# A change to a kernel

A Trainium2 kernel in raw Bass. Each change is traced through the code before it is run; then its result is given, and at the end why.

## The inputs

From the reference program:

~~~python
D_MODEL = 1024
BATCH = 1
SEQ = 512
DEPTH = 1
CHUNK = 64
N_FOX_HEADS = 8
N_SB_HEADS = 8
HEAD_DIM = D_MODEL // (N_FOX_HEADS + N_SB_HEADS)
FOX_WIDTH = N_FOX_HEADS * HEAD_DIM
SB_WIDTH = N_SB_HEADS * HEAD_DIM
MIX_WIDTH = FOX_WIDTH + SB_WIDTH
PROJ_DIM = 3 * FOX_WIDTH + N_FOX_HEADS + 3 * SB_WIDTH
Q_BLOCK = 128
N_EXPERTS = 32
TOP_K = 4
D_FF = D_MODEL
SWIGLU_LIMIT = 7.0
SWIGLU_ALPHA = 1.702
MOE_BLOCK = 128
RMS_EPS = 1e-5
kernel_name = "hymba_fox_stickbreaking_moe_block"
_drawn_inputs = setup_inputs
def setup_inputs(seed: int = 0) -> dict:
    key = jax.random.key(seed)
    ks = jax.random.split(key, 16)
    nrm = jax.random.normal
    L = DEPTH
    x = nrm(ks[0], (BATCH, SEQ, D_MODEL), jnp.float32)
    norm1_g = 1.0 + 0.02 * nrm(ks[1], (L, D_MODEL), jnp.float32)
    w_in = nrm(ks[2], (L, D_MODEL, PROJ_DIM), jnp.float32) * D_MODEL ** -0.5
    b_f = jnp.linspace(1.0, 5.0, N_FOX_HEADS, dtype=jnp.float32)[None, :] + 0.1 * nrm(ks[3], (L, N_FOX_HEADS), jnp.float32)
    g_fox = 1.0 + 0.02 * nrm(ks[4], (L, FOX_WIDTH), jnp.float32)
    g_sb = 1.0 + 0.02 * nrm(ks[5], (L, SB_WIDTH), jnp.float32)
    w_out = nrm(ks[6], (L, MIX_WIDTH, D_MODEL), jnp.float32) * MIX_WIDTH ** -0.5
    norm2_g = 1.0 + 0.02 * nrm(ks[7], (L, D_MODEL), jnp.float32)
    w_router = nrm(ks[8], (L, D_MODEL, N_EXPERTS), jnp.float32) * D_MODEL ** -0.5
    b_router = 0.01 * nrm(ks[9], (L, N_EXPERTS), jnp.float32)
    w1 = nrm(ks[10], (L, N_EXPERTS, D_MODEL, 2 * D_FF), jnp.float32) * D_MODEL ** -0.5
    b1 = 0.01 * nrm(ks[11], (L, N_EXPERTS, 2 * D_FF), jnp.float32)
    w2 = nrm(ks[12], (L, N_EXPERTS, D_FF, D_MODEL), jnp.float32) * D_FF ** -0.5
    b2 = 0.01 * nrm(ks[13], (L, N_EXPERTS, D_MODEL), jnp.float32)
    norm_f_g = 1.0 + 0.02 * nrm(ks[14], (D_MODEL,), jnp.float32)
    return {"x": x, "norm1_g": norm1_g, "w_in": w_in, "b_f": b_f, "g_fox": g_fox,
            "g_sb": g_sb, "w_out": w_out, "norm2_g": norm2_g, "w_router": w_router,
            "b_router": b_router, "w1": w1, "b1": b1, "w2": w2, "b2": b2,
            "norm_f_g": norm_f_g}
def setup_inputs(seed=0):
    import zlib
    import numpy as np
    out = dict(_drawn_inputs(seed))
    spreads = {}
    factors = {'b1': 8.0, 'b2': 8.0, 'norm_f_g': 2.876}
    for name, (base, spread) in spreads.items():
        noise = np.random.default_rng([zlib.crc32(name.encode()), seed]).standard_normal(out[name].shape)
        drawn = base * np.exp(spread * noise) if base else spread * noise
        out[name] = __import__('jax').numpy.asarray(drawn.astype(out[name].dtype))
    for name, factor in factors.items():
        out[name] = (out[name] * factor).astype(out[name].dtype)
    return out
~~~

## The kernel

This version passes the check below. Parts that the changes do not touch are left out, as marked.

~~~python
import concourse.bass as bass
from concourse import mybir
from contextlib import ExitStack
F32 = mybir.dt.float32
F32R = mybir.dt.float32r
BF16 = mybir.dt.bfloat16
I32 = mybir.dt.int32
U32 = mybir.dt.uint32
ACT = mybir.ActivationFunctionType
ALU = mybir.AluOpType
AX = mybir.AxisListType
P = 128
D = 1024
KT = D // P
S = 512
TT = S // P
# ... lines 17 to 19 left out
E = 32
TOPK = 4
EPS = 1e-5
LIMIT = 7.0
ALPHA = 1.702
MASKED = -1e30
BANK = 512
SLOT = 2048
SLOTS = 12
PIECE = 1024
STAGES = 4
# ... lines 31 to 34 left out
ITEMS = E + OVER
# ... lines 36 to 38 left out
W_IN_PIECES, W_OUT_PIECES = TILES, KT
MOE0 = W_IN_PIECES + W_OUT_PIECES
OPROJ_PIECES = W_OUT_PIECES
W1P, W2P = 2 * KT, KT
# ... lines 43 to 76 left out
def build(nc, x, norm1_g, w_in, b_f, g_fox, g_sb, w_out, norm2_g, w_router, b_router, w1, b1, w2, b2,
# ... lines 78 to 82 left out
    with ExitStack() as ctx:
        def sb(name, shape, dt=F32):
            return ctx.enter_context(nc.sbuf_tensor(name, shape, dt))
        def sem(name):
            return ctx.enter_context(nc.semaphore(name))
        tn_d = nc.dram_tensor("tn_scratch", (S, D), F32, kind="Internal").ap()
        x2_d = nc.dram_tensor("x2_scratch", (S, D), F32, kind="Internal").ap()
        ring = sb("ring", [P, SLOTS * SLOT])
        ring_at = nc.sbuf_base - 4 * SLOTS * SLOT
        stage_hi = sb("stage_hi", [P, STAGES, PIECE], F32R)
# ... lines 93 to 95 left out
        qk = sb("qk", [P, 16, S])
        qk_at = nc.sbuf_base - 4 * 16 * S
        room = sb("room", [P, 2560])
        room_at = nc.sbuf_base - 4 * 2560
        identF = sb("identF", [P, P])
# ... lines 101 to 106 left out
        before = sb("before", [P, P], BF16)
# ... lines 108 to 112 left out
        wtab = sb("wtab", [P, ITEMS])
        seltab = sb("seltab", [P, ITEMS])
# ... lines 115 to 119 left out
        def over(name, shape, dt, at):
            return nc.alloc_sbuf_tensor_at(name, shape, dt, offset=at)[:]
        def in_slot(name, shape, dt, z, first=0):
            return over(name, shape, dt, ring_at + 4 * (z * SLOT + first))
# ... lines 124 to 129 left out
        aT_hi = act_hi[:, D:2 * D].rearrange("p (k s) -> p k s", k=KT)
        aT_lo = act_lo[:, D:2 * D].rearrange("p (k s) -> p k s", k=KT)
        def slot(z):
            return ring[:, z * SLOT:(z + 1) * SLOT]
# ... lines 134 to 158 left out
        v_lo = over("v_lo", [P, 2, TT, P], F32R, qk_at + 20480)
        vT = over("vT", [P, S], F32, qk_at + 24576)
        c_all = over("c_all", [P, S], F32R, qk_at + 26624)
        sel8 = over("sel8", [P, NH, P], F32R, qk_at + 28672)
        pbuf = over("pbuf", [P, 2, 2, BANK], F32, room_at)
        tri_raw = over("tri_raw", [P, P], F32, room_at)
# ... lines 165 to 173 stand in the diff
        x2 = [ring[:, 10 * SLOT + t * D:10 * SLOT + (t + 1) * D] for t in range(TT)]
        tn = [qk2[:, i, :] for i in (0, 1, 4, 5)]
        tT = [slot(6 + h).rearrange("p (k t) -> p k t", k=4) for h in range(2)]
        ohslot = over("ohslot", [P, 16, P], F32R, qk_at + 16 * S)
        over_slot = over("over_slot", [P, 16, P], F32R, qk_at + 32 * S)
        pay_at = qk_at + 48 * S + 4 * 1208
        pays = [over("pay01", [P, 8, 3, E], F32R, pay_at), in_slot("pay2", [P, 4, 3, E], F32R, 8, 1632),
                over("pay3", [P, 4, 3, E], F32R, pay_at)]
        over_pay = over("over_pay", [P, 16, 3, WIDE], F32R, pay_at)
# ... lines 183 to 191 stand in the diff
        glu = qk2[:, 1, :]
        lin = qk2[:, 2, :]
        sig = qk2[:, 3, :]
        yout = qk2[:, 4, :]
        gfb = qk2[:, 5, :]
        rt = qk[:, 12:16, :].rearrange("p a t -> p (a t)")
        sq_out = qk2[:, 3, :]
        def part(o, n):
            return rt[:, o:o + n]
        oh = part(0, 512).rearrange("p (a e) -> p a e", e=E)
        lg = part(512, 128)
        w4 = part(640, 16)
# ... lines 204 to 210 left out
        jm = part(788, 16)
        oba_k = part(804, 16)
        nov = part(820, 32)
        incl = part(852, 32)
        oba = part(884, 32)
        w_lo = part(916, 16)
        pick = part(952, 256).rearrange("p (a e) -> p a e", e=E)
        none = part(1976, 16)
        eidx = part(1992, OVER)
        zpair = [ctx.enter_context(nc.psum_tensor(f"zpair{i}", [P, 2, BANK], F32)) for i in range(2)]
        bank = [zpair[i // 2][:, i % 2, :] for i in range(4)]
        bank += [ctx.enter_context(nc.psum_tensor(f"bank{i}", [P, BANK], F32))[:] for i in range(4, 8)]
        obank = bank[6:8]
        fbank = [bank[i] for i in (0, 1, 4, 5, 2, 3, 6, 7)]
        pos_bank = [fbank[1], fbank[5], fbank[7]]
        ss1, rs1, r1 = cols[:, 0:4], cols[:, 4:8], cols[:, 8:12]
# ... lines 227 to 242 left out
        full = [sem(f"slot{z}_full") for z in range(SLOTS)]
        x_in = [sem(f"x_in{t}") for t in range(TT)]
        g1_in, vec_in, wrt_in = sem("g1_in"), sem("vec_in"), sem("wrt_in")
        g2_in, bias_in, gf_in = sem("g2_in"), sem("bias_in"), sem("gf_in")
        consts = sem("consts")
        split_hi, split_lo = sem("split_hi"), sem("split_lo")
        used = sem("pieces_used")
        h_sq, h_rs, h_norm, h_turned, h_hi, h_lo = (sem(n) for n in ("h_sq", "h_rs", "h_norm", "h_turned", "h_hi", "h_lo"))
        proj_hi, proj_lo, vt_copied, v_turned = (sem(n) for n in ("proj_hi", "proj_lo", "vt_copied", "v_turned"))
        f_split, f_mm, f_steps, c_split = sem("f_split"), sem("f_mm"), sem("f_steps"), sem("c_split")
        scored, neg_ready, p_ready, ps_ready = sem("scored"), sem("neg_ready"), sem("p_ready"), sem("ps_ready")
        pt_turned, pt_hi_r, pt_lo_r, pvf_done = sem("pt_turned"), sem("pt_hi_ready"), sem("pt_lo_ready"), sem("pvf_done")
        absz, e_ready, ln_ready, sp_raw, sp_ready = (sem(n) for n in ("absz", "e_ready", "ln_ready", "sp_raw", "sp_ready"))
        loga_ready, a_ready, av_hi_r, av_lo_r, pvs_done = (sem(n) for n in ("loga_ready", "a_ready", "av_hi_ready", "av_lo_ready", "pvs_done"))
        mix_hi, mix_sq, mix_lo, sq_added = sem("mix_hi"), sem("mix_sq"), sem("mix_lo"), sem("sq_added")
        tri_ready = sem("tri_ready")
        ssm_done, oproj, x2_add = sem("ssm_done"), sem("oproj"), sem("x2_add")
        sq_summed = sem("sq_summed")
        rsm_ready, ms_read = sem("rsm_ready"), sem("ms_read")
        x2_in, x2_sq, x2_rs, tn_ready = [sem(f"x2_in{h}") for h in range(2)], sem("x2_sq"), sem("x2_rs"), sem("tn_ready")
        r2_ready = sem("r2_ready")
        x2_out, tn_out = sem("x2_out"), sem("tn_out")
        x2_turned, tT_copied, logits_done, x2_gained = (sem(n) for n in ("x2_turned", "tT_copied", "logits_done", "x2_gained"))
        wrg_ready, lg_mm = sem("wrg_ready"), sem("lg_mm")
        exp_in, exp_out, onehots, pos_mm, counted = (sem(n) for n in ("exp_in", "exp_out", "onehots", "pos_mm", "counted"))
        w_ready, pay_ready, slots_ready, tab_mm, tables, wt_copied = (sem(n) for n in ("w_ready", "pay_ready", "slots_ready", "tab_mm", "tables", "wt_copied"))
# ... lines 269 to 277 stand in the diff
        fin_sq, fin_rs, fin_ready, out_done = (sem(n) for n in ("fin_sq", "fin_rs", "fin_ready", "out_done"))
        fin_in = [sem(f"fin_in{t}") for t in range(TT)]
        steps = {n: sem(n + "_steps") for n in ("pool", "dve")}
        count = {n: 0 for n in steps}
# ... lines 282 to 284 left out
        def link(eng, name, ins):
            count[name] += 1
            ins.then_inc(steps[name], 1)
# ... lines 288 to 290 left out
        def piece_ap(g):
            raw = slot(w_slot(piece_load(g)))
            if g < TILES:
                half = g // 3 % 2
# ... lines 295 to 304 left out
        class Run:
# ... lines 306 to 309 left out
            def split(self, r, j):
                return r * SPLIT + (self.split0 - W2P + j + 1)
# ... lines 312 to 323 left out
        def _(sp):
# ... lines 325 to 342 left out
            def load_w1(e, k, z):
                sp.dma_start(slot(z), w1_d[e, k]).then_inc(full[z], 16)
            for t in range(TT):
                if t % 2 == 0:
                    sp.wait_ge(split_lo, W_IN_PIECES + 2 + t)
                sp.dma_start(x2[t], x_d[t * P:(t + 1) * P, :]).then_inc(x2_in[t // 2], 16)
            sp.wait_ge(split_lo, W_IN_PIECES + 6)
            sp.dma_start(wrt, w_router_d.rearrange("(k p) e -> p k e", p=P)).then_inc(wrt_in, 16)
            sp.dma_start(brb, b_router[0:1, :].partition_broadcast(P)).then_inc(wrt_in, 16)
            sp.dma_start(g2b, norm2_g[0:1, :].partition_broadcast(P)).then_inc(g2_in, 16)
# ... lines 353 to 359 stand in the diff
            sp.wait_ge(ssm_done, 2)
            load_w1(0, 3, moe_slot(3))
            def load_body(e_w1, e_w2, c, waits):
                z = (c + 8) % SLOTS
                if waits is not None:
                    sp.wait_ge(*waits)
                if c < KT:
                    src = w1_d[e_w1, c] if isinstance(e_w1, int) else \
                        w1_d[bass.ds(e_w1, 1), c].rearrange("e p n -> p (e n)")
                    sp.dma_start(slot(z), src).then_inc(full[z], 16)
                else:
                    k = 2 * (c - KT)
                    src = w2_d[e_w2, k:k + 2].rearrange("k p n -> p k n") if isinstance(e_w2, int) else \
                        w2_d[bass.ds(e_w2, 1), k:k + 2].rearrange("e k p n -> p (e k) n")
                    sp.dma_start(slot(z).rearrange("p (k n) -> p k n", k=2), src).then_inc(full[z], 16)
# ... lines 375 to 381 stand in the diff
            sp.wait_ge(logits_done, 1)
            sp.wait_ge(gathered, 16)
            for c in (6, 7):
# ... lines 385 to 394 stand in the diff
            with sp.Fori(2, E) as t:
                for c in range(SLOTS):
                    load_body(t, t - 1, c, MAIN.freed(t - 1, c))
            for c in range(KT, SLOTS):
# ... lines 399 to 406 left out
            with sp.If(n_over > 0):
# ... lines 408 to 411 left out
                for c in range(KT):
                    z = moe_slot(c)
                    sp.wait_ge(*MAIN.freed(E - 1, c + 4))
                    sp.dma_start(slot(z), w1_d[bass.ds(e0, 1), c].rearrange("e p n -> p (e n)")).then_inc(full[z], 16)
# ... lines 416 to 430 left out
            for t in range(TT):
                sp.dma_start(total(t), x2_d[t * P:(t + 1) * P, :]).then_inc(fin_in[t], 16)
# ... lines 433 to 436 left out
            sp.wait_ge(tn_out, 16 * TT)
        @block.gpsimd
        def _(pool):
# ... lines 440 to 449 left out
            def constant(ins):
                made[0] += 1
                ins.then_inc(consts, 1)
# ... lines 453 to 500 left out
            def scatter(i):
# ... lines 502 to 506 left out
                nc.gpsimd.indirect_dma_start(out=x2_d[:, :], out_offset=bass.IndirectOffsetOnAxis(ap=sidx[:, 0:1], axis=0),
                                             in_=yout, in_offset=None, bounds_check=bound, oob_is_err=False,
                                             compute_op=ALU.add).then_inc(scattered, 16)
                pool.wait_ge(scattered, i * 16 + 16)
                pool.sem_inc(yout_free, 1)
            def gained(t):
                pool.wait_ge(x2_add, 2 * TT + 2 * t + 2)
                nc.gpsimd.tensor_tensor(tn[t], x2[t], g2b, ALU.mult).then_inc(x2_gained, 1)
            def payload(g):
# ... lines 516 to 520 left out
                for c, values in enumerate((row1, w_hi.bitcast(F32), w_lo)):
                    ins = nc.gpsimd.tensor_tensor(pays[g][:, :, c, :], oh[:, a:a + n], values[:, a:a + n].unsqueeze(2).to_broadcast([P, n, E]), ALU.mult)
                ins.then_inc(pay_ready, 1)
# ... lines 524 to 528 left out
            gained(3)
            payload(1)
            payload(2)
            pool.wait_ge(tn_out, 16 * TT)
            nc.gpsimd.memset(gath, 0.0).then_inc(gath_zero, 1)
# ... lines 534 to 541 stand in the diff
            def summed(x):
                for n in (16, 8, 4, 2, 1):
                    step(nc.gpsimd.tensor_tensor(x[:, :, 0:n], x[:, :, 0:n], x[:, :, n:2 * n], ALU.add))
            step(nc.gpsimd.tensor_tensor(over_oba, oh, oba.unsqueeze(1).to_broadcast([P, 16, E]), ALU.mult))
            summed(over_oba)
            step(nc.gpsimd.tensor_tensor(oba_k, over_oba[:, :, 0], jm, ALU.add))
# ... lines 548 to 553 left out
            pool.wait_ge(x2_out, 16 * TT)
# ... lines 555 to 572 left out
        def _(act):
            def hi(dst, src, wait_full, wait_used):
                if wait_full is not None:
                    act.wait_ge(*wait_full)
                if wait_used is not None:
                    act.wait_ge(used, wait_used)
                nc.scalar.copy(dst, src).then_inc(split_hi, 1)
# ... lines 580 to 585 left out
            def h_scale(t):
# ... lines 587 to 589 left out
                nc.scalar.activation(rs1[:, t:t + 1], ss1[:, t:t + 1], ACT.Ln, scale=1.0 / D, bias=epsc).then_inc(h_sq, 1)
# ... lines 591 to 608 left out
            def proj_evac(tile):
                p, r = divmod(tile, 3)
                b = bank[4 + (tile + (tile >= F_AT)) % 2]
                act.wait_ge(used, tile + 1)
                if r == 2:
                    if p:
                        act.wait_ge(v_turned, p)
                    nc.scalar.copy(vT[:], b).then_inc(vt_copied, 1)
# ... lines 617 to 621 left out
            def v_evac(p):
# ... lines 623 to 626 left out
                nc.scalar.copy(v_hi[:, p % 2], b.rearrange("p (t d) -> p t d", t=TT)).then_inc(proj_hi, 1)
# ... lines 628 to 648 left out
            def fox_exp(s):
# ... lines 650 to 656 left out
                for m in range(2):
                    ins = nc.scalar.activation(pbuf[:, b, m, 0:n], zpair[b][:, m, 0:n], ACT.Exp,
                                               bias=negmax[:, 2 * b + m:2 * b + m + 1],
                                               accum_out=rsum[:, 2 * b + m:2 * b + m + 1])
                ins.then_inc(p_ready, 1)
# ... lines 662 to 670 left out
            def mix_evac(kind, c):
                hi_t = stick_hi if kind else fox_hi
                act.wait_ge(*((pvs_done, TT * (c + 1)) if kind else (pvf_done, c + 1)))
                for m in range(2):
                    half = slice(64 * m, 64 * m + 64)
                    nc.scalar.activation(hi_t[half, c, :], obank[m][half, :], ACT.Copy,
                                         scale=gmix[half, 4 * kind + c:4 * kind + c + 1]).then_inc(mix_hi, 1)
# ... lines 678 to 681 left out
                for m in range(2):
                    half = slice(64 * m, 64 * m + 64)
                    dst = sq_new if c else sq_sum[kind]
                    nc.scalar.activation(dst[half, :], obank[m][half, :], ACT.Square).then_inc(mix_sq, 1)
# ... lines 686 to 696 left out
            nc.scalar.copy(wf_hi[:].rearrange("p k (g c) -> p k g c", g=4)[:, :, :, 0:NH],
                           wfraw[:].unsqueeze(2).to_broadcast([P, KT, 4, NH])).then_inc(f_split, 1)
# ... lines 699 to 709 left out
            for s in range(STEPS + 1):
# ... lines 711 to 726 left out
                    forget_gate()
                if s == STICK + 3:
                    scale_of_norm(1)
                if TT < s < STICK + TT and s % TT == 1:
# ... lines 731 to 739 stand in the diff
            def squares_of(t):
                act.wait_ge(x2_add, 2 * TT + 2 * t + 2)
                nc.scalar.activation(sq_out, x2[t], ACT.Square, accum_out=ss2[:, t:t + 1]).then_inc(x2_sq, 1)
            def root(t):
                act.wait_ge(x2_sq, t + 1)
                nc.scalar.activation(rs2[:, t:t + 1], ss2[:, t:t + 1], ACT.Ln, scale=1.0 / D, bias=epsc).then_inc(x2_rs, 1)
                act.wait_ge(x2_rs, t + 1)
                nc.scalar.activation(r2[:, t:t + 1], rs2[:, t:t + 1], ACT.Exp, scale=-0.5).then_inc(r2_ready, 1)
            def normal(t):
                act.wait_ge(x2_gained, t + 1)
# ... lines 750 to 768 left out
            squares_of(3)
            turned(6)
            turned(7)
            root(3)
# ... lines 773 to 781 stand in the diff
                   (full[z], turns) if h == 0 else None, used_at)
            def x_evac(t):
                act.wait_ge(x_turned, t + 1)
                nc.scalar.copy(xT_hi[:, 0:4, :], bank[6][:].rearrange("p (k t) -> p k t", k=4)).then_inc(xT_hi_r, 1)
                nc.scalar.copy(xT_hi[:, 4:8, :], bank[7][:].rearrange("p (k t) -> p k t", k=4)).then_inc(xT_hi_r, 1)
            def a_evac(t):
                act.wait_ge(a_turned, t + 1)
                for h in range(2):
                    nc.scalar.copy(aT_hi[:, 4 * h:4 * h + 4, :], bank[6 + h][:].rearrange("p (k t) -> p k t", k=4)).then_inc(aT_hi_r, 1)
            def gate(t):
                act.wait_ge(clipped, 2 * t + 1)
                wait(act, act_made, t)
                nc.scalar.activation(sig, glu, ACT.Gelu_apprx_sigmoid).then_inc(sig_done, 1)
            def y_evac(t, used_at):
                act.wait_ge(used, used_at)
                act.wait_ge(yout_free, t + 1)
                act.wait_ge(weight_ready, t + 1)
                for h in range(2):
                    ins = nc.scalar.activation(yout[:, h * BANK:(h + 1) * BANK], bank[4 + h][:], ACT.Copy,
                                               scale=wcol[:])
                ins.then_inc(y_ready, 1)
            def run_items(run):
                q0, n, b, T0 = run.first, run.n, run.base, run.turn0
                ub = b - OPROJ_PIECES
                def turns(z, k):
# ... lines 807 to 813 stand in the diff
                    else:
                        hi_moe(j, z, turns(z, T0 + 1), ub + j - STAGES + 1)
                gate(q0)
                x_evac(q0 + 1)
                if b == MOE0:
                    act.wait_ge(over_copied, 1)
                    nc.scalar.copy(wtab[:, E:ITEMS], bank[5][:, P + WIDE:P + WIDE + OVER]).then_inc(over_copied, 1)
# ... lines 821 to 852 left out
            for t in range(TT):
# ... lines 854 to 856 left out
                nc.scalar.activation(rs3[:, t:t + 1], ss3[:, t:t + 1], ACT.Sqrt, scale=1.0 / D, bias=epsc).then_inc(fin_rs, 1)
        @block.vector
        def _(dve):
            def chained(ins):
                link(dve, "dve", ins)
            def loose(ins):
                count["dve"] += 1
                ins.then_inc(steps["dve"], 1)
            def lo(dst, src, hi_ap, g1):
                dve.wait_ge(split_hi, g1)
                nc.vector.tensor_tensor(dst, src, hi_ap.bitcast(F32), ALU.subtract).then_inc(split_lo, 1)
# ... lines 868 to 870 left out
            def h_scaled(t):
                dve.wait_ge(h_rs, t + 1)
                nc.vector.scalar_tensor_tensor(out=xs[t], in0=xs[t], scalar=r1[:, t:t + 1], in1=g1b,
                                               op0=ALU.mult, op1=ALU.mult).then_inc(h_norm, 1)
            def h_rest(j):
# ... lines 876 to 878 left out
                nc.vector.tensor_tensor(hT_lo[a], bank[j].rearrange("p (k t) -> p k t", k=4),
                                        hT_hi[a].bitcast(F32), ALU.subtract).then_inc(h_lo, 1)
# ... lines 881 to 891 left out
            def proj_lo_part(tile):
# ... lines 893 to 895 left out
                if r == 2:
                    if p >= 2:
                        dve.wait_ge(*((pvs_done, TT * (p - 1)) if p < 6 else (pvf_done, p - 5)))
                    nc.vector.tensor_tensor(v_lo[:, p % 2], b.rearrange("p (t d) -> p t d", t=TT),
                                            v_hi[:, p % 2].bitcast(F32), ALU.subtract).then_inc(proj_lo, 1)
# ... lines 901 to 904 left out
                nc.vector.scalar_tensor_tensor(out=l[:, p % 2, :], in0=b, scalar=1.0 if r else HD ** -0.5,
                                               in1=h[:, p % 2, :].bitcast(F32), op0=ALU.mult, op1=ALU.subtract).then_inc(proj_lo, 1)
            def forget_gate(part):
                if part == 0:
                    dve.wait_ge(f_mm, 1)
                    nc.vector.tensor_scalar(f_sum[:], bank[5], bfc, None, ALU.add).then_inc(f_steps, 1)
                    dve.wait_ge(f_steps, 1)
                    nc.vector.scalar_tensor_tensor(out=f_neg[:], in0=f_sum[:], scalar=-1.0, in1=f_sum[:], op0=ALU.mult, op1=ALU.min).then_inc(f_steps, 1)
# ... lines 913 to 916 left out
                else:
                    nc.vector.tensor_copy(c_all[:], f_sum[:]).then_inc(c_split, 1)
                    dve.wait_ge(c_split, 1)
                    for g in (1, 3):
                        r = slice(32 * g, 32 * g + 32)
                        ins = nc.vector.tensor_tensor(c_all[r, :], f_sum[r, :], c_all[r, :].bitcast(F32), ALU.subtract)
# ... lines 923 to 953 left out
            def fox_scale(s):
# ... lines 955 to 957 left out
                for m in range(2):
                    ins = nc.vector.tensor_scalar(pbuf[:, b, m, 0:n], pbuf[:, b, m, 0:n],
# ... lines 960 to 967 left out
            def mix_lo_part(kind, c):
                hi_t, lo_t = (stick_hi, stick_lo) if kind else (fox_hi, fox_lo)
                done = 2 * (4 * (1 - kind) + c)
                for m in range(2):
                    half = slice(64 * m, 64 * m + 64)
# ... lines 973 to 976 left out
                if c:
                    if c > 1:
                        dve.wait_ge(sq_added, 3 * (1 - kind) + c - 1)
                    ins = nc.vector.tensor_tensor(sq_sum[kind][:], sq_sum[kind][:], sq_new[:], ALU.add).then_inc(sq_added, 1)
# ... lines 981 to 1051 left out
            nc.vector.tensor_tensor(wrg, wrt, g2col.unsqueeze(2).to_broadcast([P, KT, E]), ALU.mult).then_inc(wrg_ready, 1)
# ... lines 1053 to 1055 left out
            def lists(g):
# ... lines 1057 to 1072 left out
                nc.vector.tensor_tensor(w4[:, a].rearrange("p (t k) -> p t k", k=TOPK), v84[:, :, 0:TOPK],
                                        v84[:, :, 0:1].to_broadcast([P, n, TOPK]), ALU.subtract).then_inc(exp_in, 1)
# ... lines 1075 to 1078 left out
                with nc.allow_low_precision(reason="the sum of at most one 1 and zeros is exact"):
                    nc.vector.tensor_reduce(chosen[:, ts[0] * E:(ts[0] + n) * E].rearrange("p (t e) -> p t e", e=E),
                                            oh[:, a].rearrange("p (t k) e -> p t e k", k=TOPK), AX.X, ALU.add).then_inc(onehots, 1)
            def softmax(g):
# ... lines 1083 to 1091 left out
                nc.vector.tensor_tensor(w_lo[:, a], w4[:, a], w_hi[:, a].bitcast(F32), ALU.subtract).then_inc(w_ready, 1)
            def slots(g):
# ... lines 1094 to 1098 left out
                chained(nc.vector.tensor_tensor(pick[:, 0:TOPK * n].rearrange("p (t k) e -> p t k e", k=TOPK),
                                                oh[:, a].rearrange("p (t k) e -> p t k e", k=TOPK),
                                                pos.unsqueeze(2).to_broadcast([P, n, TOPK, E]), ALU.mult))
                chained(nc.vector.tensor_reduce(pos_k[:, a], pick[:, 0:TOPK * n], AX.X, ALU.add))
                nc.vector.tensor_tensor(ohslot[:, a], iotas[:].unsqueeze(1).to_broadcast([P, TOPK * n, P]),
# ... lines 1104 to 1113 stand in the diff
            softmax(0)
            lists(1)
            slots(0)
            softmax(1)
            lists(2)
            slots(1)
            softmax(2)
# ... lines 1121 to 1126 stand in the diff
                chained(nc.vector.tensor_scalar(nov, cnt, float(P), None, ALU.is_gt))
                for j in (2, 3):
                    chained(nc.vector.scalar_tensor_tensor(out=nov, in0=cnt, scalar=float(j * P), in1=nov, op0=ALU.is_gt, op1=ALU.add))
                chained(nc.vector.tensor_tensor_scan(incl, nov, ones[:, 0:E], 0.0, ALU.add, ALU.mult))
                chained(nc.vector.tensor_tensor(oba, incl, nov, ALU.subtract))
                chained(nc.vector.tensor_scalar(jk, pos_k, float(P), None, ALU.is_ge))
                for j in (2, 3):
                    chained(nc.vector.scalar_tensor_tensor(out=jk, in0=pos_k, scalar=float(j * P), in1=jk, op0=ALU.is_ge, op1=ALU.add))
                chained(nc.vector.scalar_tensor_tensor(out=slot_k, in0=jk, scalar=-float(P), in1=pos_k, op0=ALU.mult, op1=ALU.add))
                chained(nc.vector.tensor_scalar(none, jk, 0.0, -float(S), ALU.is_equal, ALU.mult))
                nc.vector.scalar_tensor_tensor(out=jm, in0=jk, scalar=-1.0, in1=none, op0=ALU.add, op1=ALU.add).then_inc(over_in, 1)
                dve.wait_ge(wt_copied, 1)
                chained(nc.vector.tensor_tensor(wtab[:, 0:E], wtab[:, 0:E], bank[5][:, 2 * E:3 * E], ALU.add))
            def over_lists():
# ... lines 1141 to 1145 left out
                nc.vector.tensor_tensor(over_hit, iotas[:, 0:WIDE].unsqueeze(1).to_broadcast([P, 16, WIDE]),
                                        oba_k.unsqueeze(2).to_broadcast([P, 16, WIDE]), ALU.is_equal).then_inc(over_cmp, 1)
            def over_tables():
                chained(nc.vector.tensor_scalar(seltab[:, E:ITEMS], eidx, pmod, None, ALU.is_equal))
                chained(nc.vector.tensor_scalar(eidtab[0:1, 0:OVER], eidx[0:1, :], E - 1.0, None, ALU.min))
                chained(nc.vector.tensor_copy(novi[:], incl[0:1, E - 1:E]))
                dve.wait_ge(over_mm, 1)
# ... lines 1153 to 1159 stand in the diff
            def turned_lo(dst_lo, dst_hi, ready, done, t):
                for h in range(2):
                    n = 4
                    dve.wait_ge(ready, t * 2 + (h + 1))
                    nc.vector.tensor_tensor(dst_lo[:, 4 * h:4 * h + n, :], bank[6 + h][:, 0:n * P].rearrange("p (k t) -> p k t", k=n),
                                            dst_hi[:, 4 * h:4 * h + n, :].bitcast(F32), ALU.subtract).then_inc(done, 1)
            def at_col(tab, i, rows=P):
                return tab[0:rows, i:i + 1] if isinstance(i, int) else tab[0:rows, bass.ds(i, 1)]
# ... lines 1168 to 1176 stand in the diff
            def clip(t, part_, used_at):
                if part_ == 0:
                    dve.wait_ge(used, used_at)
                    wait(dve, sig_done, t)
                    for h in range(2):
                        ins = nc.vector.tensor_scalar(glu[:, h * BANK:(h + 1) * BANK], bank[h][:], LIMIT, None, ALU.min)
                else:
                    wait(dve, a_turned, t)
                    for h in range(2):
                        ins = nc.vector.tensor_scalar(lin[:, h * BANK:(h + 1) * BANK], bank[2 + h][:], LIMIT, -LIMIT,
                                                      ALU.min, ALU.max)
                ins.then_inc(clipped, 1)
            def gated(t):
                dve.wait_ge(sig_done, t + 1)
                dve.wait_ge(clipped, t * 2 + 2)
                nc.vector.scalar_tensor_tensor(out=lin, in0=lin, scalar=1.0, in1=sig, op0=ALU.add, op1=ALU.mult).then_inc(act_made, 1)
            def run_items(run):
                q0, n, b = run.first, run.n, run.base
# ... lines 1195 to 1206 stand in the diff
                        over_lists()
                if b == MOE0:
                    dve.wait_ge(over_made, 1)
                clip(q0, 0, ub + W1P)
                clip(q0, 1, ub + W1P)
                turned_lo(xT_lo, xT_hi, xT_hi_r, xT_lo_r, q0 + 1)
                if b == MOE0:
                    over_tables()
                def body(r, first=False, last=False):
                    t = r + q0
                    for j in range(W1P + W2P):
                        lo_moe(j, (j // 2 + 8) % SLOTS, run.split(r, j))
# ... lines 1219 to 1225 stand in the diff
                        if j == 12:
                            turned_lo(aT_lo, aT_hi, aT_hi_r, aT_lo_r, t - 1)
                        if j == 17:
                            clip(t, 0, r * 24 + (ub - 8 + W1P))
# ... lines 1230 to 1236 left out
                body(n - 1, last=True)
                gated(q0 + n - 1)
                turned_lo(aT_lo, aT_hi, aT_hi_r, aT_lo_r, q0 + n - 1)
                for j in range(W2P):
# ... lines 1241 to 1247 stand in the diff
            with dve.If(n_over > 0):
                run_items(REST)
            dve.wait_ge(gf_in, 16)
            def final(t):
# ... lines 1252 to 1254 left out
                nc.vector.scalar_tensor_tensor(out=acc, in0=acc, scalar=r3[:, t:t + 1], in1=gfb, op0=ALU.mult,
                                               op1=ALU.mult).then_inc(fin_ready, 1)
# ... lines 1257 to 1259 left out
        def _(pe):
# ... lines 1261 to 1272 left out
            def project(tile, k):
# ... lines 1274 to 1283 left out
                if k == KT - 1:
                    mm.then_inc(used, 1)
# ... lines 1286 to 1298 left out
            def z_scores(s):
# ... lines 1300 to 1307 left out
                for w, x in ((k_hi, q_hi), (k_hi, q_lo), (k_lo, q_hi)):
                    for m in range(2):
                        half = slice(64 * m, 64 * m + 64)
# ... lines 1311 to 1336 left out
            def scores(s):
# ... lines 1338 to 1349 left out
                for w, x in ((q_hi, k_hi), (q_hi, k_lo), (q_lo, k_hi)):
                    for m in range(2):
                        half = slice(64 * m, 64 * m + 64)
                        pe.matmul(zb[m][:, 0:n], w[half, b, i * P:(i + 1) * P], x[half, b, 0:n],
                                  start=False, stop=False, skip_group_check=True)
                for m in range(2):
                    half = slice(64 * m, 64 * m + 64)
# ... lines 1357 to 1442 left out
            pe.wait_ge(split_lo, MOE0 - 1)
# ... lines 1444 to 1452 left out
            pe.wait_ge(split_lo, MOE0)
# ... lines 1454 to 1514 left out
            mm.then_inc(counted, 1)
            table(2)
            def over_table():
                pe.wait_ge(over_made, 1)
                pe.wait_ge(wt_copied, 1)
# ... lines 1520 to 1523 left out
            def turn_x(t):
                pe.wait_ge(gathered, t * 16 + 16)
                for k in range(KT):
                    mm = pe.transpose(bank[6 + k // 4][:, k % 4 * P:(k % 4 + 1) * P], gath[:, k * P:(k + 1) * P], identF[:])
                mm.then_inc(x_turned, 1)
            def turn_a(t):
                pe.wait_ge(act_made, t + 1)
                for k in range(KT):
                    mm = pe.transpose(bank[6 + k // 4][:, k % 4 * P:(k % 4 + 1) * P], lin[:, k * P:(k + 1) * P], identF[:])
                mm.then_inc(a_turned, 1)
            def bias_1(t):
                pe.wait_ge(sel1_r, t + 1)
                wait(pe, clipped, t * 2)
                for c in (0, 2, 1, 3):
# ... lines 1538 to 1561 stand in the diff
                turn_x(q0 + 1)
                if b == MOE0:
                    over_table()
                def body(r, last=False):
                    t = r + q0
                    bias_1(t)
                    pe.wait_ge(xT_lo_r, t * 2 + 2)
                    for j in range(W1P):
                        multiply(j, run.split(r, j), xT_hi, xT_lo, j // 2, 2 * (j % 2), j >= W1P - 2)
                        if j == 8:
                            turn_a(t - 1)
# ... lines 1573 to 1591 stand in the diff
            with pe.If(n_over > 0):
                run_items(REST)
_INS = ["x", "norm1_g", "w_in", "b_f", "g_fox", "g_sb", "w_out", "norm2_g", "w_router", "b_router",
        "w1", "b1", "w2", "b2", "norm_f_g"]
# ... lines 1596 to 1609 left out
~~~

## The check

Each version is built for the chip and then run in the instruction-level simulator with its race detector on. The run must end, and the outputs must be finite and agree with the reference within bounds. A version can fail by a data race, a semaphore race, a deadlock, NaN or inf, wrong values, a read of memory that it has not written, or a refusal by the build. The simulator fills memory that was never written with NaN and refuses most reads of bytes that still belong to an earlier tile.

## Change 1, to the kernel above

~~~diff
--- before.py
+++ after.py
@@ -165,9 +165,8 @@
         one_raw = over("one_raw", [P, P], F32, room_at + 512)
         f_max = over("f_max", [P, S], F32, room_at + 8192)
         bias1 = over("bias1", [P, D], F32R, room_at)
-        bias2 = over("bias2", [P, BANK], F32R, room_at + 4096)
+        wdT = over("wdT", [P, S], F32R, room_at + 4096)
         sel1 = over("sel1", [P, P], F32R, room_at + 6144)
-        sel2 = over("sel2", [P, P], F32R, room_at + 6656)
         sq_sum = [f_sum, f_neg]
         sq_new = f_max
         qk2 = qk[:].rearrange("p (a b) t -> p a (b t)", b=2)
@@ -183,9 +182,13 @@
         w_hi = over("w_hi", [P, 16], F32R, qk_at + 48 * S + 4 * 936)
         over_oba = qk[:, 4, :].rearrange("p (a e) -> p a e", e=E)
         over_le = qk[:, 5, 0:OVER * E].rearrange("p (i e) -> p i e", e=E)
+        dense_k = qk[:, 4, :].rearrange("p (a e) -> p a e", e=E)
+        dense = qk[:, 7, 256:256 + TT * E].rearrange("p (t e) -> p t e", e=E)
+        folded = [qk[:, 8 + n, :] for n in range(4)]
         over_hit = qk[:, 7, 0:16 * WIDE].rearrange("p (a n) -> p a n", n=WIDE)
         b1raw = slot(9)[:, 0:D]
-        b2raw = slot(9)[:, D:D + BANK]
+        b2raw = slot(9)[:, D:2 * D]
+        b2r = in_slot("b2r", [P, D], F32R, 8)
         g2b = slot(8)[:, 0:D]
         small = slot(8)[:, D:2 * D]
         gath = qk2[:, 0, :]
@@ -269,9 +272,11 @@
         over_in, over_item, over_cmp, over_made, over_mm, over_copied, over_ready = (
             sem(n) for n in ("over_in", "over_item", "over_cmp", "over_made", "over_mm", "over_copied", "over_ready"))
         bias_hi, bias_lo = sem("bias_hi"), sem("bias_lo")
+        dense_r, dense_mm, wdT_hi, wdT_lo = sem("dense_ready"), sem("dense_mm"), sem("wdT_hi"), sem("wdT_lo")
+        fold_mm, fold_out, fold_added = sem("fold_mm"), sem("fold_out"), sem("fold_added")
         gath_zero = sem("gath_zero")
         idx_copied, gathered, x_turned, xT_hi_r, xT_lo_r = (sem(n) for n in ("idx_copied", "gathered", "x_turned", "xT_hi_ready", "xT_lo_ready"))
-        sel1_r, sel2_r, sel1_used, clipped, sig_done, act_made = (sem(n) for n in ("sel1_ready", "sel2_ready", "bias1_added", "clipped", "sig_done", "act_made"))
+        sel1_r, sel1_used, clipped, sig_done, act_made = (sem(n) for n in ("sel1_ready", "bias1_added", "clipped", "sig_done", "act_made"))
         weight_ready = sem("weight_ready")
         a_turned, aT_hi_r, aT_lo_r, y_ready = (sem(n) for n in ("a_turned", "aT_hi_ready", "aT_lo_ready", "y_ready"))
         sidx_copied, scattered, all_scattered, yout_free = (sem(n) for n in ("sidx_copied", "scattered", "all_scattered", "yout_free"))
@@ -353,7 +358,8 @@
             sp.wait_ge(split_lo, W_IN_PIECES + 8)
             for g in range(4):
                 sp.dma_start(b1raw[32 * g:32 * g + 32, :], b1[0][:, g // 2 * D:(g // 2 + 1) * D]).then_inc(bias_in, 16)
-                sp.dma_start(b2raw[32 * g:32 * g + 32, :], b2[0][:, g // 2 * BANK:(g // 2 + 1) * BANK]).then_inc(bias_in, 16)
+                if g < 3:
+                    sp.dma_start(b2raw[32 * g:32 * g + 32, :], b2[0]).then_inc(bias_in, 16)
             sp.wait_ge(pvf_done, PAIRS)
             for c in range(3):
                 load_w1(0, c, moe_slot(c))
@@ -375,7 +381,6 @@
             for t in range(TT):
                 sp.wait_ge(tn_ready, t + 1)
                 sp.dma_start(tn_d[t * P:(t + 1) * P, :], tn[t]).then_inc(tn_out, 16)
-                sp.dma_start(x2_d[t * P:(t + 1) * P, :], x2[t]).then_inc(x2_out, 16)
             sp.wait_ge(oproj, 16)
             for c in (4, 5):
                 load_w1(0, c, moe_slot(c))
@@ -385,10 +390,13 @@
                 load_w1(0, c, moe_slot(c))
             for c in range(SLOTS):
                 if c == 0:
-                    sp.wait_ge(tables, 1)
+                    sp.wait_ge(fold_mm, 2 * TT)
                 if c == 1:
-                    sp.wait_ge(bias_lo, 4)
+                    sp.wait_ge(bias_lo, 3)
                 if c == 2:
+                    for t in range(TT):
+                        sp.wait_ge(fold_added, 2 * t + 2)
+                        sp.dma_start(x2_d[t * P:(t + 1) * P, :], x2[t]).then_inc(x2_out, 16)
                     sp.wait_ge(x2_out, 16 * TT)
                     sp.wait_ge(x2_turned, 2 * TT)
                 load_body(1, 0, c, None if c < 4 else MAIN.freed_first(c - 4))
@@ -534,8 +542,17 @@
             pool.sem_inc(yout_free, 1)
             pool.wait_ge(gath_zero, 1)
             pool.wait_ge(tables, 1)
+            def fold_add(n):
+                t, h = n // 2, n % 2
+                pool.wait_ge(fold_out, n + 1)
+                half = x2[t][:, h * BANK:(h + 1) * BANK]
+                nc.gpsimd.tensor_tensor(half, half, folded[n % 4], ALU.add).then_inc(fold_added, 1)
             gather(0)
+            for n in range(4):
+                fold_add(n)
             gather(1)
+            for n in range(4, 8):
+                fold_add(n)
             pool.wait_ge(over_in, 1)
             def step(ins):
                 link(pool, "pool", ins)
@@ -731,9 +748,8 @@
                     mix_evac(1, s // TT - 1)
             mix_evac(0, PAIRS - 1)
             scale_of_norm(0)
-            act.wait_ge(bias_in, 128)
+            act.wait_ge(bias_in, 112)
             nc.scalar.copy(bias1[:], b1raw).then_inc(bias_hi, 1)
-            nc.scalar.copy(bias2[:], b2raw).then_inc(bias_hi, 1)
             def turned(j):
                 act.wait_ge(x2_turned, j + 1)
                 nc.scalar.copy(tT[j % 2][:, :, j // 2 * P:(j // 2 + 1) * P], fbank[j].rearrange("p (k t) -> p k t", k=4)).then_inc(tT_copied, 1)
@@ -773,9 +789,19 @@
             normal(3)
             weights_exp(1)
             weights_exp(2)
+            act.wait_ge(x2_gained, TT)
+            nc.scalar.copy(b2r[0:96, :], b2raw[0:96, :]).then_inc(bias_hi, 1)
             nc.scalar.preload_act_table_set("gelu_apprx_sigmoid_and_others")
-            act.wait_ge(tables, 1)
-            nc.scalar.copy(wtab[:, 0:E], bank[5][:, E:2 * E]).then_inc(wt_copied, 1)
+            def fold_head():
+                act.wait_ge(tables, 1)
+                nc.scalar.copy(wtab[:, 0:E], bank[5][:, E:2 * E]).then_inc(wt_copied, 1)
+                act.wait_ge(dense_mm, 1)
+                nc.scalar.copy(wdT[0:96, :], bank[4][0:96, :]).then_inc(wdT_hi, 1)
+            def fold_evac(n):
+                act.wait_ge(fold_mm, n + 1)
+                if n >= 4:
+                    act.wait_ge(fold_added, n - 3)
+                nc.scalar.copy(folded[n % 4], bank[n % 4]).then_inc(fold_out, 1)
             def hi_moe(j, z, turns, used_at):
                 h = j % 2
                 hi(stage_hi[:, j % STAGES, :], slot(z)[:, h * PIECE:(h + 1) * PIECE],
@@ -807,7 +833,14 @@
                     return 16 * (loads_before(z) + k)
                 for j in range(W1P):
                     if j == STAGES:
+                        if b == MOE0:
+                            fold_head()
+                            for n in range(4):
+                                fold_evac(n)
                         x_evac(q0)
+                        if b == MOE0:
+                            for n in range(4, 8):
+                                fold_evac(n)
                     z = moe_slot(j // 2)
                     if b == MOE0 and j < STAGES:
                         hi_moe(j, z, turns(z, T0 + 1), None)
@@ -1104,10 +1137,9 @@
                                         pos_k[:, a].unsqueeze(2).to_broadcast([P, TOPK * n, P]), ALU.is_equal).then_inc(slots_ready, 1)
             for j in range(6):
                 add_oproj(1, j, fbank[j])
-            dve.wait_ge(bias_hi, 2)
+            dve.wait_ge(bias_hi, 1)
             for r in (slice(32, 64), slice(96, 128)):
                 nc.vector.tensor_tensor(bias1[r, :], b1raw[r, :], bias1[r, :].bitcast(F32), ALU.subtract).then_inc(bias_lo, 1)
-                nc.vector.tensor_tensor(bias2[r, :], b2raw[r, :], bias2[r, :].bitcast(F32), ALU.subtract).then_inc(bias_lo, 1)
             add_oproj(1, 6, fbank[6])
             lists(0)
             add_oproj(1, 7, fbank[7])
@@ -1121,6 +1153,10 @@
             slots(2)
             dve.wait_ge(tab_mm, 3)
             nc.vector.tensor_scalar(gtab[:, 0:E], bank[5][:, 0:E], AWAY, None, ALU.add).then_inc(tables, 1)
+            chained(nc.vector.tensor_tensor(dense_k, oh, w4.unsqueeze(2).to_broadcast([P, 16, E]), ALU.mult))
+            nc.vector.tensor_reduce(dense, dense_k.rearrange("p (t k) e -> p t e k", k=TOPK), AX.X, ALU.add).then_inc(dense_r, 1)
+            dve.wait_ge(bias_hi, 2)
+            nc.vector.tensor_tensor(b2r[64:96, :], b2raw[64:96, :], b2r[64:96, :].bitcast(F32), ALU.subtract).then_inc(bias_lo, 1)
             def overflow():
                 cnt = bank[1][:, 2 * E:3 * E]
                 dve.wait_ge(counted, 1)
@@ -1153,7 +1189,6 @@
                 nc.vector.tensor_scalar(gtab[:, E:ITEMS], bank[5][:, P:P + OVER], AWAY, None, ALU.add).then_inc(over_copied, 1)
                 dve.wait_ge(over_copied, 2)
                 nc.vector.tensor_tensor(wtab[:, E:ITEMS], wtab[:, E:ITEMS], bank[5][:, P + 2 * WIDE:P + 2 * WIDE + OVER], ALU.add).then_inc(over_ready, 1)
-            overflow()
             def lo_moe(j, z, at):
                 h = j % 2
                 lo(stage_lo[:, j % STAGES, :], slot(z)[:, h * PIECE:(h + 1) * PIECE], stage_hi[:, j % STAGES, :], at)
@@ -1168,9 +1203,6 @@
             def select1(i):
                 wait(dve, sel1_used, i)
                 nc.vector.tensor_copy(sel1[:], at_col(seltab, i).to_broadcast([P, P])).then_inc(sel1_r, 1)
-            def select2(i, used_at):
-                dve.wait_ge(used, used_at)
-                nc.vector.tensor_copy(sel2[:], at_col(seltab, i).to_broadcast([P, P])).then_inc(sel2_r, 1)
             def weights(i):
                 wait(dve, y_ready, i)
                 nc.vector.tensor_copy(wcol[:], at_col(wtab, i)).then_inc(weight_ready, 1)
@@ -1195,12 +1227,15 @@
                 ub = b - OPROJ_PIECES
                 select1(q0)
                 for j in range(W1P):
+                    if j == 2 and b == MOE0:
+                        dve.wait_ge(wdT_hi, 1)
+                        nc.vector.tensor_tensor(wdT[32:64, :], bank[4][32:64, :], wdT[32:64, :].bitcast(F32), ALU.subtract).then_inc(wdT_lo, 1)
                     if j == STAGES:
                         turned_lo(xT_lo, xT_hi, xT_hi_r, xT_lo_r, q0)
+                        if b == MOE0:
+                            overflow()
+                        weights(q0)
                     lo_moe(j, moe_slot(j // 2), run.split0 + j + 1)
-                    if j == 2:
-                        select2(q0, ub)
-                        weights(q0)
                     if j == 4:
                         select1(q0 + 1)
                     if j == 8 and b == MOE0:
@@ -1219,7 +1254,6 @@
                         if j == 1:
                             gated(t - 1)
                         if j == 5 and not first:
-                            select2(t - 1, r * 24 + (ub - 8))
                             weights(t - 1)
                         if j == 7 and not last:
                             select1(t + 1)
@@ -1241,7 +1275,6 @@
                     c = (24 * n - 8) // 2 + j // 2
                     lo_moe(j, moe_slot(c), run.split(n, j))
                     if j == 0:
-                        select2(q0 + n - 1, ub + 24 * n - 8)
                         weights(q0 + n - 1)
             run_items(MAIN)
             n_over = dve.value_load(novi[0:1, 0:1], min_val=0, max_val=OVER)
@@ -1538,24 +1571,44 @@
                     half = slice(64 * (c // 2), 64 * (c // 2) + 64)
                     mm = pe.matmul(bank[c][:], sel1[half, :], bias1[half, c % 2 * BANK:(c % 2 + 1) * BANK], start=True, stop=False)
                 mm.then_inc(sel1_used, 1)
-            def bias_2(t):
-                pe.wait_ge(sel2_r, t + 1)
+            def second_free(t):
                 wait(pe, y_ready, t)
                 pe.wait_ge(over_ready, 1)
-                for c in range(2):
-                    half = slice(64 * c, 64 * c + 64)
-                    pe.matmul(bank[4 + c][:], sel2[half, :], bias2[half, :], start=True, stop=False)
-            def multiply(j, at, T_hi, T_lo, k, b0, stop):
+            def dense_turn():
+                pe.wait_ge(dense_r, 1)
+                for t in range(TT):
+                    mm = pe.transpose(bank[4][0:96, t * P:(t + 1) * P], dense[:, t:t + 1, :].to_broadcast([P, 3, E]), identF[:])
+                mm.then_inc(dense_mm, 1)
+            def fold(n):
+                t, h = n // 2, n % 2
+                if n == 0:
+                    pe.wait_ge(wdT_lo, 1)
+                    pe.wait_ge(bias_lo, 3)
+                if n >= 4:
+                    pe.wait_ge(fold_out, n - 3)
+                pe.matmul(bank[n % 4], wdT[0:96, t * P:(t + 1) * P], b2r[0:96, h * BANK:(h + 1) * BANK],
+                          start=True, stop=True).then_inc(fold_mm, 1)
+            def multiply(j, at, T_hi, T_lo, k, b0, stop, start=False):
                 pe.wait_ge(split_lo, at)
                 for (w, m) in ((T_hi, stage_hi), (T_hi, stage_lo), (T_lo, stage_hi)):
                     for h in range(2):
                         mm = pe.matmul(bank[b0 + h][:], w[:, k, :], m[:, j % STAGES, h * BANK:(h + 1) * BANK],
-                                       start=False, stop=stop and w is T_lo)
+                                       start=start and w is T_hi and m is stage_hi, stop=stop and w is T_lo)
                 mm.then_inc(used, 1)
             def run_items(run):
                 q0, n, b, T0 = run.first, run.n, run.base, run.turn0
-                bias_1(q0)
-                turn_x(q0)
+                if b == MOE0:
+                    dense_turn()
+                    for n in range(4):
+                        fold(n)
+                    turn_x(q0)
+                    for n in range(4, 8):
+                        fold(n)
+                    pe.wait_ge(fold_out, 8)
+                    bias_1(q0)
+                else:
+                    bias_1(q0)
+                    turn_x(q0)
                 pe.wait_ge(xT_lo_r, 2 * q0 + 2)
                 for j in range(W1P):
                     multiply(j, run.split0 + j + 1, xT_hi, xT_lo, j // 2, 2 * (j % 2), j >= W1P - 2)
@@ -1573,19 +1626,19 @@
                     pe.wait_ge(aT_lo_r, t * 2)
                     if not last:
                         turn_x(t + 1)
-                    bias_2(t - 1)
+                    second_free(t - 1)
                     for j in range(W2P):
-                        multiply(j, run.split(r, W1P + j), aT_hi, aT_lo, j, 4, j == KT - 1)
+                        multiply(j, run.split(r, W1P + j), aT_hi, aT_lo, j, 4, j == KT - 1, j == 0)
                 body(1)
                 with pe.Fori(2, n - 1) as r:
                     body(r)
                 body(n - 1, last=True)
                 turn_a(q0 + n - 1)
                 pe.wait_ge(aT_lo_r, 2 * (q0 + n))
-                bias_2(q0 + n - 1)
+                second_free(q0 + n - 1)
                 for j in range(W2P):
-                    multiply(j, run.split(n, j), aT_hi, aT_lo, j, 4, j == KT - 1)
-            pe.wait_ge(bias_lo, 4)
+                    multiply(j, run.split(n, j), aT_hi, aT_lo, j, 4, j == KT - 1, j == 0)
+            pe.wait_ge(bias_lo, 2)
             run_items(MAIN)
             pe.wait_ge(over_ready, 1)
             n_over = pe.value_load(novi[0:1, 0:1], min_val=0, max_val=OVER)
~~~

### Trace

1. Hunks in order.
 - Layout: `bias2` and `sel2` go; `wdT` takes room bytes 4096 to 6144. `dense_k` is qk row 4, `dense` is half of row 7, `folded` is rows 8 to 11. `b2raw` widens to slot 9 columns 1024 to 2047; `b2r` is slot 8 columns 0 to 1023.
 - Semaphores: dense, wdT and fold names are added and `sel2_r` goes.
 - SP: three b2 copies. The x2 stores move to c == 2 behind `fold_added`. c == 0 waits `fold_mm` 8 and c == 1 waits `bias_lo` 3.
 - Pool: eight `fold_add` calls around the gathers.
 - ACT: `b2r` copy, `fold_head`, and `fold_evac` inside `run_items`.
 - DVE: dense table, `b2r` low part, wdT low part. `overflow()` moves into `run_items` at j == STAGES, and `weights` moves there too.
 - PE: `dense_turn`, `fold`, `second_free`, and `multiply` with `start`. The wait before MAIN becomes `bias_lo` 2.

2. Bias loads. There are four b1 copies and three b2 copies, so 7 * 16 = 112, which matches `act.wait_ge(bias_in, 112)`. The b2 copies fill partitions 0 to 95, exactly the range that `b2r[0:96]` reads. The bias copy of b1 gives `bias_hi` 1, and the `b2r` copy gives 2. On DVE the two b1 subtractions give `bias_lo` 1 and 2, and the `b2r` subtraction gives 3. The counts agree.

3. Does `b2r` overwrite `g2b`, which shares slot 8 columns 0 to 1023? Pool reads `g2b` in `gained`, and ACT waits `x2_gained` TT before the copy. `pay2` starts at column 1632, beyond `b2r`. The SP load of slot 8 follows `fold_mm` 8, so the fold matmuls have finished reading it. Slot 9 is loaded after `bias_lo` 3. Both slots are ordered.

4. Fold arithmetic. Row groups 0 and 2 of `wdT` hold the high part and group 1 the low part. In `b2r`, groups 0 and 1 are high and group 2 is low. The products are hi*hi, lo*hi and hi*lo, the intended three terms. Each is a 96-row contraction into 512 columns, one bank. `dense` comes from `oh` times `w4`; the softmax lines that would normalise `w4` are left out. The operands are in SBUF and the output in PSUM, as TensorE requires. Pool reads only SBUF in `fold_add`.

5. x2 and its stores. `fold_add(n)` for t = n // 2 changes both halves, and SP waits 2t + 2 before each store. Scatter adds need the stores, and the printed Pool context has `pool.wait_ge(x2_out, 16 * TT)`. The load of slot 10 follows `x2_out` 64. This closes.

6. `folded` rows 8 to 11 are `qk2[4]` and `qk2[5]`, that is `tn[2]` and `tn[3]`. SP stores them with `tn_out`. ACT's `fold_evac(0)` waits `fold_mm` 1, whose chain is `dense_r`, `wdT_lo` and `bias_lo` 3. No printed link there carries `tn_out`; only Pool waits for it, before `gath_zero`. `payload(2)` comes before that Pool wait, so it does not carry it either. Per the Trainium skill's DMA page, only the full completion semaphore shows that a DMA is done. This is an open hazard, though left-out ACT or DVE lines could close it.

7. What does the moved `overflow()` read? `cnt = bank[1][:, 2 * E:3 * E]`, written by PE before `counted`. Before the change it ran ahead of DVE's `run_items`, so ahead of `select1(q0)`. PE's first overwrite of bank 1 was `bias_1(q0)`, behind `pe.wait_ge(sel1_r, t + 1)`. That semaphore therefore protected the counts.

8. The new DVE order is `select1(0)`, lo pieces 0 and 1, `wdT_lo`, pieces 2 and 3, then at j = 4 `turned_lo` and `overflow()`. The new PE order is `dense_turn`, `fold(0)` to `fold(3)`, `turn_x(0)`, `fold(4)` to `fold(7)`, a wait on `fold_out` 8, then `bias_1(0)`. `fold(1)` writes all 512 columns of bank 1 with `start=True`, after `wdT_lo`. DVE reaches `overflow()` only after `xT_hi_r` 2, which follows `x_turned`, which follows `fold(1)` in PE order. The counts in columns 64 to 95 are always gone by then.

9. Are the later writes of bank 1 ordered with that read? `fold(5)` waits `fold_out` 2, given by ACT before `x_evac(0)`. Nothing in it waits on DVE after `wdT_lo`. `bias_1(0)` waits `fold_out` 8, `sel1_r` 1 and `clipped` at 0, and none of these follows `overflow()`. The first wait that does stand behind DVE's turned data, `xT_lo_r`, comes after `bias_1` and is also satisfied before `overflow()`. So DVE's reads of `cnt` in `nov` and its two following steps are unordered against PE's `fold(5)` and `bias_1(0)` writes. ACT's `fold_evac(5)` also reads bank 1 in this window. The Trainium skill's PSUM page says two engines in one bank and quadrant must be kept apart by semaphores, reads included.

10. Loop names. PE `run_items` sets `n` to `run.n` and then executes `for n in range(4)` and `for n in range(4, 8)`. Afterwards n is 7. ACT's function does the same with `fold_evac`. PE then runs body(1), `Fori(2, 6)`, body(6) as last, and a tail for item 6. DVE keeps the full count and treats body(7) as another item. PE's tail waits `aT_lo_r` 14, which DVE gives only at j == 12 of body(7). DVE needs ACT's splits to get there. ACT's later splits wait for `used` from PE's tail, if its left-out tail follows the usual four-stage wait. Even otherwise, `select1(8)` on DVE wants an eighth `sel1_used`, and PE performs only seven `bias_1` calls in MAIN. The run stalls there at the latest.

11. Weighing. Two faults are firm: the bank 1 hazard at the first item's fourth piece, and the stall near item 7. The bank 1 accesses come much earlier and lack an ordering edge on every schedule, so a detector should report them first. The stall is the alternative if reporting waits for the end of the run. The destroyed counts would also falsify the overflow decision. The forecast is a data race on bank 1 between DVE's `overflow()` and PE's fold or bias matmuls.

Verdict before the run: it fails with a data race (chance of passing: 2 in 100).

### Result

The version was refused by the build.

~~~text
AssertionError: matmul: the stationary operand (lhsT) lowers to [[8192, 128], [0, 3], [1, 32]], which must be a [K, M] pattern with exactly one free dimension (got 3 dims including the partition dim); slice or rearrange lhsT so its free dims merge (the compiler back end: "RHS AP can only have one free dimension")
  line 1292, in build: @block.tensor
  line 1642, in _: run_items(MAIN)
  line 1601, in run_items: dense_turn()
  line 1580, in dense_turn: mm = pe.transpose(bank[4][0:96, t * P:(t + 1) * P], dense[:, t:t + 1, :].to_broadcast([P, 3, E]), identF[:])
~~~

## Trying a fix

The build refuses `dense_turn`: `dense[:, t:t + 1, :].to_broadcast([P, 3, E])` is the stationary operand and lowers to `[[8192, 128], [0, 3], [1, 32]]`. Here 8192 is qk's row pitch, and the zero step repeating 32 columns three times cannot merge with the unit step. The added transpose set this off. The repair can supply 96 consecutive columns per `t`: three reductions can write the copies into 3 * 4 * 32 = 384 columns of row 7. `over_hit` reuses them only after `wdT_hi`. One flat operand retains one transpose per `t`; separate column tiles would need more. No other printed stationary operand is broadcast. Faults of steps 6, 8, 9 and 10 stand behind the refusal: `tn_out`, the moved `overflow()`, and the rebound `n`; they are mended too.

~~~diff
--- before.py
+++ after.py
@@ -184,5 +184,5 @@
         over_le = qk[:, 5, 0:OVER * E].rearrange("p (i e) -> p i e", e=E)
         dense_k = qk[:, 4, :].rearrange("p (a e) -> p a e", e=E)
-        dense = qk[:, 7, 256:256 + TT * E].rearrange("p (t e) -> p t e", e=E)
+        dense = qk[:, 7, 0:3 * TT * E]
         folded = [qk[:, 8 + n, :] for n in range(4)]
         over_hit = qk[:, 7, 0:16 * WIDE].rearrange("p (a n) -> p a n", n=WIDE)
@@ -796,4 +796,5 @@
                 act.wait_ge(tables, 1)
                 nc.scalar.copy(wtab[:, 0:E], bank[5][:, E:2 * E]).then_inc(wt_copied, 1)
+                act.wait_ge(tn_out, 16 * TT)
                 act.wait_ge(dense_mm, 1)
                 nc.scalar.copy(wdT[0:96, :], bank[4][0:96, :]).then_inc(wdT_hi, 1)
@@ -836,10 +837,10 @@
                         if b == MOE0:
                             fold_head()
-                            for n in range(4):
-                                fold_evac(n)
+                            for i in range(4):
+                                fold_evac(i)
                         x_evac(q0)
                         if b == MOE0:
-                            for n in range(4, 8):
-                                fold_evac(n)
+                            for i in range(4, 8):
+                                fold_evac(i)
                     z = moe_slot(j // 2)
                     if b == MOE0 and j < STAGES:
@@ -1155,5 +1156,8 @@
             nc.vector.tensor_scalar(gtab[:, 0:E], bank[5][:, 0:E], AWAY, None, ALU.add).then_inc(tables, 1)
             chained(nc.vector.tensor_tensor(dense_k, oh, w4.unsqueeze(2).to_broadcast([P, 16, E]), ALU.mult))
-            nc.vector.tensor_reduce(dense, dense_k.rearrange("p (t k) e -> p t e k", k=TOPK), AX.X, ALU.add).then_inc(dense_r, 1)
+            for g in range(3):
+                ins = nc.vector.tensor_reduce(dense.rearrange("p (t g e) -> p t g e", g=3, e=E)[:, :, g, :],
+                                              dense_k.rearrange("p (t k) e -> p t e k", k=TOPK), AX.X, ALU.add)
+            ins.then_inc(dense_r, 1)
             dve.wait_ge(bias_hi, 2)
             nc.vector.tensor_tensor(b2r[64:96, :], b2raw[64:96, :], b2r[64:96, :].bitcast(F32), ALU.subtract).then_inc(bias_lo, 1)
@@ -1190,4 +1194,5 @@
                 dve.wait_ge(over_copied, 2)
                 nc.vector.tensor_tensor(wtab[:, E:ITEMS], wtab[:, E:ITEMS], bank[5][:, P + 2 * WIDE:P + 2 * WIDE + OVER], ALU.add).then_inc(over_ready, 1)
+            overflow()
             def lo_moe(j, z, at):
                 h = j % 2
@@ -1233,6 +1238,4 @@
                     if j == STAGES:
                         turned_lo(xT_lo, xT_hi, xT_hi_r, xT_lo_r, q0)
-                        if b == MOE0:
-                            overflow()
                         weights(q0)
                     lo_moe(j, moe_slot(j // 2), run.split0 + j + 1)
@@ -1578,5 +1581,5 @@
                 pe.wait_ge(dense_r, 1)
                 for t in range(TT):
-                    mm = pe.transpose(bank[4][0:96, t * P:(t + 1) * P], dense[:, t:t + 1, :].to_broadcast([P, 3, E]), identF[:])
+                    mm = pe.transpose(bank[4][0:96, t * P:(t + 1) * P], dense[:, t * 3 * E:(t + 1) * 3 * E], identF[:])
                 mm.then_inc(dense_mm, 1)
             def fold(n):
@@ -1600,9 +1603,9 @@
                 if b == MOE0:
                     dense_turn()
-                    for n in range(4):
-                        fold(n)
+                    for i in range(4):
+                        fold(i)
                     turn_x(q0)
-                    for n in range(4, 8):
-                        fold(n)
+                    for i in range(4, 8):
+                        fold(i)
                     pe.wait_ge(fold_out, 8)
                     bias_1(q0)
~~~

Each transpose now has one 96-column free dimension, so the build should accept it. `overflow()` again reads bank 1 before `wdT_lo` and `sel1_r` let PE overwrite it; its `wt_copied` wait needs no later DVE step. The fold loops leave `n` alone, and `tn_out` at 64 protects `folded`. The 384 columns fit row 7. Risks are a left-out user of that row, a left-out reader of `g2b`, or an unseen ordering gap; passing is more likely than not. Chance of passing: 66 in 100.

The patched version passed the check.

The run confirms that the stored copies build and that the patched version passes; it was not run on a chip. The three copies cure the refusal. No run tested the `tn_out` wait, the moved `overflow()` or the renamed loops alone, so no run shows that any of them is needed. Moving `overflow()` back undoes that part of the change: on DVE it stands ahead of the first low splits again. The `tn_out` wait could also stand just before `fold_evac(0)`.

## Why change 1 failed

The rule, that a stationary operand be a [K, M] pattern with exactly one free dimension, comes from the message. Two free dimensions of more than one element each merge only when the outer step equals the inner step times the inner count; here that would be 32, and the broadcast's step is 0. Before the change, b2 was added through `sel2` and `bias2`, plain two-dimensional tiles, and `dense_turn` did not exist, so no broadcast reached this operand.

On a chip. The build refuses this version, so no program exists and nothing reaches a chip.

The trace in hindsight. Step 4 stopped short. What it says of the `fold` operands holds, but it checked only that operands are in SBUF with the output in PSUM, and no step worked out the pattern of `dense[:, t:t + 1, :].to_broadcast([P, 3, E])`. Whether a stationary operand may have two free dimensions was the question to ask.

Steps 8 and 9 describe a gap in the bank 1 ordering that no run showed, because the build stopped first. The patched version closes it by calling `overflow()` before `run_items`. Step 6's open hazard is closed by the `tn_out` wait in `fold_head`, though left-out lines might have closed it already. Step 10's reused `n` is replaced by `i` in the `run_items` of both PE and ACT.

Step 11 ranked the race first without having cleared the build, so its forecast was wrong. It also places the hazard at the fourth piece, but `overflow()` stood at j == 4, after four pieces and ahead of the fifth. Step 10's body count holds. Step 1 has a slip that does not bear on the result: `dense` takes `TT * E`, or 128, of the 512 columns of row 7, a quarter and not half. Step 6 has another: SP also waits for `tn_out`, at the end of its printed code, though that does not order ACT's copy.

To carry over. When a matmul or transpose gains a broadcast or rearranged stationary operand, write out its step and count pairs and check that the free dimensions merge into one, before tracing any ordering.
